# A change to a kernel

A Trainium2 kernel in Tile. Each change is traced through the code before it is run; then its result is given, and at the end why.

## The reference

~~~python
import jax, jax.numpy as jnp
from jax import lax
import numpy as np
D_MODEL = 1024
BATCH = 1
SEQ = 1024
DEPTH = 1
D_MIX = D_MODEL
D_CONV = D_MIX // 2
CONV_GROUPS = 8
CONV_GROUP_DIM = D_CONV // CONV_GROUPS
CONV_WIDTH = 3
GDN_HEADS = 4
GDN_HEAD_DIM = (D_MIX - D_CONV) // GDN_HEADS
GDN_WIDTH = GDN_HEADS * GDN_HEAD_DIM
GDN_CONV_WIDTH = 4
GDN_CHUNK = 64
D_FF = 2816
NORM_EPS = 1e-6
D_IN_PROJ = 3 * D_CONV + 4 * GDN_WIDTH + 2 * GDN_HEADS
kernel_name = 'hybrid_conv_gdn_macaron'
def rmsnorm(x, w, eps=NORM_EPS):
    xf = x.astype(jnp.float32)
    y = xf * lax.rsqrt(jnp.mean(xf * xf, axis=-1, keepdims=True) + eps)
    return (y * w.astype(jnp.float32)).astype(x.dtype)
def l2norm(x, eps=NORM_EPS):
    return x * lax.rsqrt(jnp.sum(x * x, axis=-1, keepdims=True) + eps)
def swiglu_ffn(x, w_in, w_out):
    gate, up = jnp.split(x @ w_in, 2, axis=-1)
    return (jax.nn.silu(gate) * up) @ w_out
def causal_depthwise_conv(x, w):
    K, C = w.shape
    return lax.conv_general_dilated(
        x, w[:, None, :].astype(x.dtype), window_strides=(1,), padding=[(K - 1, 0)],
        dimension_numbers=('NWC', 'WIO', 'NWC'), feature_group_count=C)
def short_conv_mixer(b_gate, c_gate, h, conv_w, out_gain):
    y = b_gate * causal_depthwise_conv(c_gate * h, conv_w)
    bsz, t, _ = y.shape
    y = rmsnorm(y.reshape(bsz, t, CONV_GROUPS, CONV_GROUP_DIM),
                out_gain.reshape(CONV_GROUPS, CONV_GROUP_DIM))
    return y.reshape(bsz, t, D_CONV)
def gated_delta_rule_chunked(q, k, v, g, beta):
    bsz, t, nh, dk = q.shape
    dv = v.shape[-1]
    c = GDN_CHUNK
    n = t // c
    q = q * (dk ** -0.5)
    to_chunks = lambda a: a.reshape(bsz, n, c, nh, a.shape[-1]).transpose(0, 3, 1, 2, 4)
    q, k, v = to_chunks(q), to_chunks(k), to_chunks(v)
    beta = beta.reshape(bsz, n, c, nh).transpose(0, 3, 1, 2)
    g = jnp.cumsum(g.reshape(bsz, n, c, nh).transpose(0, 3, 1, 2), axis=-1)
    k_beta = k * beta[..., None]
    v_beta = v * beta[..., None]
    causal = jnp.tril(jnp.ones((c, c), dtype=bool))
    strict = jnp.tril(jnp.ones((c, c), dtype=bool), -1)
    gdiff = g[..., :, None] - g[..., None, :]
    decay = jnp.exp(jnp.where(causal, gdiff, -jnp.inf))
    lower = jnp.where(strict, jnp.einsum('bhncd,bhnsd->bhncs', k_beta, k) * decay, 0.0)
    rhs = jnp.concatenate([v_beta, k_beta * jnp.exp(g)[..., None]], axis=-1)
    sol = lax.linalg.triangular_solve(lower, rhs, left_side=True, lower=True, unit_diagonal=True)
    u, w = sol[..., :dv], sol[..., dv:]
    attn_intra = jnp.where(causal, jnp.einsum('bhncd,bhnsd->bhncs', q, k) * decay, 0.0)
    q_dec = q * jnp.exp(g)[..., None]
    k_dec = k * jnp.exp(g[..., -1:] - g)[..., None]
    g_last = jnp.exp(g[..., -1])
    xs = tuple(jnp.moveaxis(a, 2, 0) for a in (q_dec, k_dec, u, w, attn_intra, g_last))
    def step(state, inp):
        q_c, k_c, u_c, w_c, a_c, gl = inp
        v_new = u_c - jnp.einsum('bhck,bhkv->bhcv', w_c, state)
        o_c = jnp.einsum('bhck,bhkv->bhcv', q_c, state) + jnp.einsum('bhcs,bhsv->bhcv', a_c, v_new)
        state = state * gl[..., None, None] + jnp.einsum('bhck,bhcv->bhkv', k_c, v_new)
        return state, o_c
    s0 = jnp.zeros((bsz, nh, dk, dv), jnp.float32)
    _, o = lax.scan(step, s0, xs)
    return o.transpose(1, 0, 3, 2, 4).reshape(bsz, t, nh, dv)
def gated_deltanet_mixer(q, k, v, z, b, a, conv_w, A_log, dt_bias, norm_w):
    bsz, t, _ = q.shape
    qkv = jax.nn.silu(causal_depthwise_conv(jnp.concatenate([q, k, v], axis=-1), conv_w))
    q, k, v = jnp.split(qkv.astype(jnp.float32), 3, axis=-1)
    heads = lambda a_: a_.reshape(bsz, t, GDN_HEADS, GDN_HEAD_DIM)
    q, k, v = l2norm(heads(q)), l2norm(heads(k)), heads(v)
    beta = jax.nn.sigmoid(b.astype(jnp.float32))
    g = -jnp.exp(A_log.astype(jnp.float32)) * jax.nn.softplus(a.astype(jnp.float32) + dt_bias.astype(jnp.float32))
    o = gated_delta_rule_chunked(q, k, v, g, beta)
    o = rmsnorm(o, norm_w) * jax.nn.silu(heads(z).astype(jnp.float32))
    return o.reshape(bsz, t, GDN_WIDTH).astype(z.dtype)
def setup_inputs(seed: int = 0) -> dict:
    key = jax.random.key(seed)
    ks = jax.random.split(key, 20)
    nrm = lambda k_, shape, fan_in: jax.random.normal(k_, shape, jnp.float32) * (fan_in ** -0.5)
    gain = lambda k_, shape: 1.0 + 0.05 * jax.random.normal(k_, shape, jnp.float32)
    L = DEPTH
    return {
        'x': jax.random.normal(ks[0], (BATCH, SEQ, D_MODEL), jnp.float32),
        'ffn1_norm': gain(ks[1], (L, D_MODEL)),
        'ffn1_w_in': nrm(ks[2], (L, D_MODEL, 2 * D_FF), D_MODEL),
        'ffn1_w_out': nrm(ks[3], (L, D_FF, D_MODEL), D_FF),
        'mix_norm': gain(ks[4], (L, D_MODEL)),
        'w_mix_in': nrm(ks[5], (L, D_MODEL, D_IN_PROJ), D_MODEL),
        'conv_short_w': nrm(ks[6], (L, CONV_WIDTH, D_CONV), CONV_WIDTH),
        'conv_out_norm': gain(ks[7], (L, D_CONV)),
        'gdn_conv_w': nrm(ks[8], (L, GDN_CONV_WIDTH, 3 * GDN_WIDTH), GDN_CONV_WIDTH),
        'gdn_A_log': jnp.log(jax.random.uniform(ks[9], (L, GDN_HEADS), jnp.float32, 1.0, 16.0)),
        'gdn_dt_bias': 1.0 + 0.1 * jax.random.normal(ks[10], (L, GDN_HEADS), jnp.float32),
        'gdn_out_norm': gain(ks[11], (L, GDN_HEAD_DIM)),
        'w_mix_out': nrm(ks[12], (L, D_MIX, D_MODEL), D_MIX),
        'ffn2_norm': gain(ks[13], (L, D_MODEL)),
        'ffn2_w_in': nrm(ks[14], (L, D_MODEL, 2 * D_FF), D_MODEL),
        'ffn2_w_out': nrm(ks[15], (L, D_FF, D_MODEL), D_FF),
        'final_norm': gain(ks[16], (D_MODEL,)),
    }
def reference(x, ffn1_norm, ffn1_w_in, ffn1_w_out, mix_norm, w_mix_in, conv_short_w, conv_out_norm,
              gdn_conv_w, gdn_A_log, gdn_dt_bias, gdn_out_norm, w_mix_out, ffn2_norm, ffn2_w_in,
              ffn2_w_out, final_norm):
    sizes = [D_CONV, D_CONV, D_CONV, GDN_WIDTH, GDN_WIDTH, GDN_WIDTH, GDN_WIDTH, GDN_HEADS, GDN_HEADS]
    splits = np.cumsum(sizes)[:-1].tolist()
    h = x
    for layer in range(DEPTH):
        h = h + 0.5 * swiglu_ffn(rmsnorm(h, ffn1_norm[layer]), ffn1_w_in[layer], ffn1_w_out[layer])
        u = rmsnorm(h, mix_norm[layer]) @ w_mix_in[layer]
        cb, cc, ch, gq, gk, gv, gz, gb, ga = jnp.split(u, splits, axis=-1)
        y_conv = short_conv_mixer(cb, cc, ch, conv_short_w[layer], conv_out_norm[layer])
        y_gdn = gated_deltanet_mixer(gq, gk, gv, gz, gb, ga, gdn_conv_w[layer], gdn_A_log[layer],
                                     gdn_dt_bias[layer], gdn_out_norm[layer])
        h = h + jnp.concatenate([y_conv, y_gdn], axis=-1) @ w_mix_out[layer]
        h = h + 0.5 * swiglu_ffn(rmsnorm(h, ffn2_norm[layer]), ffn2_w_in[layer], ffn2_w_out[layer])
    return rmsnorm(h, final_norm)
_drawn_inputs = setup_inputs
def setup_inputs(seed=0):
    import zlib
    import numpy as np
    out = dict(_drawn_inputs(seed))
    spreads = {}
    factors = {'gdn_A_log': 3.363, 'gdn_dt_bias': 8.0, 'gdn_out_norm': 3.82, 'ffn2_norm': 3.404}
    for name, (base, spread) in spreads.items():
        noise = np.random.default_rng([zlib.crc32(name.encode()), seed]).standard_normal(out[name].shape)
        drawn = base * np.exp(spread * noise) if base else spread * noise
        out[name] = __import__('jax').numpy.asarray(drawn.astype(out[name].dtype))
    for name, factor in factors.items():
        out[name] = (out[name] * factor).astype(out[name].dtype)
    return out
~~~

## The kernel

This version passes the check below. Parts that the changes do not touch are left out, as marked.

~~~python
from contextlib import ExitStack
import concourse.bass as bass
import concourse.tile as tile
from concourse import mybir
from concourse._compat import with_exitstack
F32 = mybir.dt.float32
F32R = mybir.dt.float32r
AF = mybir.ActivationFunctionType
ALU = mybir.AluOpType
P = 128
D = 1024
T = 1024
KT = D // P
KH = KT // 2
HALF = 512
NH = T // HALF
FF = 2816
NJ = FF // P
NK = NJ // 2
HEADS = 4
C = 128
NCH = T // C
CPH = NCH // NH
EPS = 1e-6
SLOTS = 56
RAWS = 8
WBUFS = 7
TEMPS = 16
# ... lines 29 to 35 stand in the diff
C_PN = C_IND + 2
C_PP = C_PN + 8
NCONST = C_PP + 8
V_N = {"ffn1": 0, "mix": 8, "ffn2": 16, "final": 24}
V_CS = 32
V_CO = V_CS + 12
V_GC = V_CO + 4
V_AL = V_GC + 48
V_DT = V_AL + 4
V_GN = V_DT + 4
NVEC = V_GN + 1
@with_exitstack
def tile_hybrid(
    ctx: ExitStack,
    tc: tile.TileContext,
    xT: bass.AP,
    xtok: bass.AP,
    w1_in: bass.AP,
    w1_out: bass.AP,
    w_qkv: bass.AP,
    w_ba: bass.AP,
    w_z: bass.AP,
    w_cv: bass.AP,
    w_mo: bass.AP,
    w2_in: bass.AP,
    w2_out: bass.AP,
    cst: bass.AP,
    eye: bass.AP,
    vec: bass.AP,
    out: bass.AP,
):
    nc = tc.nc
    PS = bass.MemoryType.PSUM
    const = ctx.enter_context(tc.tile_pool(name="const", bufs=1))
    dram = ctx.enter_context(tc.tile_pool(name="dram", bufs=1, space=bass.MemoryType.DRAM))
# ... lines 71 to 92 left out
    tasks, done_to = [], [0, 0, 0]
    def task(run=None, prep=None, load=None):
        tasks.append((load, prep, run))
    def run_tasks(to=None, between=None):
        to = len(tasks) if to is None else to
        while done_to[2] < to:
            stage = 2
            if done_to[1] < min(done_to[2] + AHEAD_PREP + 1, len(tasks)):
                stage = 0 if done_to[0] < min(done_to[1] + AHEAD_LOAD - AHEAD_PREP + 1, len(tasks)) else 1
            f = tasks[done_to[stage]][stage]
            done_to[stage] += 1
            if f is not None:
                f()
            if stage < 2:
                continue
            if between is not None:
                between()
# ... lines 110 to 140 left out
    def later(n, f):
        queue.append((count[0] + n, f))
    def tick():
        count[0] += 1
        due = [f for n, f in queue if n <= count[0]]
        queue[:] = [e for e in queue if e[0] > count[0]]
        for f in due:
            f()
    def mm3(ps, whi, wlo, xhi, xlo, start, stop):
# ... lines 150 to 152 left out
        tick()
# ... lines 154 to 157 left out
    class Norm:
        def __init__(self, hh, bank="ps"):
            self.hh, self.acc, self.rb, self.bank, self.waiting = hh, None, None, bank, []
# ... lines 161 to 167 left out
        def factor(self, total):
            ms = const.tile([P, 4], F32, name="ms", tag="ms", bufs=2)
            nc.vector.tensor_scalar(out=ms, in0=total, scalar1=1.0 / D, scalar2=EPS, op0=ALU.mult, op1=ALU.add)
            self.rs = const.tile([P, 4], F32, name="rs", tag="rs", bufs=4)
            nc.gpsimd.tensor_tensor(out=self.rs, in0=ms, in1=pneg[:, 0:4], op=ALU.pow)
# ... lines 173 to 188 left out
        def spread(self, pinned=True):
            self.rb = psum(self.bank)
            for b in range(4):
                ins = nc.tensor.matmul(out=self.rb[:, b * P:(b + 1) * P],
                                       lhsT=self.rs[:, b:b + 1].broadcast_to([P, P]),
# ... lines 194 to 197 left out
        def after(self, n, m):
            later(n, self.reduce)
            later(n + m, self.spread)
        def then(self, f):
            if self.rb is None:
                self.waiting.append(f)
            else:
                f()
    class Blocks:
# ... lines 207 to 212 left out
        def norm1(self, rb, d):
            hd_ = self.h[0][d]
            nc.vector.scalar_tensor_tensor(out=hd_, in0=hd_, scalar=self.gain(d), in1=rb,
                                           op0=ALU.mult, op1=ALU.mult)
        def split1(self, d):
            self.b["A11" if d < KH else "A12"][d % KH] = split(self.h[0][d], slot)
        def begin2(self, k):
            h2 = self.h[1]
            tc.keep_in_program_order(
                nc.scalar.activation(out=h2[k], in_=h2[k], func=AF.Copy, scale=self.gain(k)))
            nc.vector.scalar_tensor_tensor(out=h2[k], in0=h2[k + KH], scalar=self.gain(k + KH), in1=h2[k],
                                           op0=ALU.mult, op1=ALU.add)
        def sums(self, part, rb):
            h, b = self.h, self.b
            if part == 0:
                for k in range(KH):
                    s1, s2 = h[1][k], h[0][k]
                    nc.vector.tensor_tensor(out=s1, in0=s1, in1=rb, op=ALU.mult)
                    nc.vector.tensor_tensor(out=s2, in0=s2, in1=s1, op=ALU.subtract)
                    b["S1"][k] = split(s1, slot)
                    b["nS2"][k] = split(s2, slot)
            if part == 1:
                for k in range(KH):
                    a22, s2 = h[1][k + KH], h[0][k]
                    nc.vector.scalar_tensor_tensor(out=a22, in0=a22, scalar=self.gain(k + KH), in1=rb,
                                                   op0=ALU.mult, op1=ALU.mult)
                    s4 = temp(F32, "s4")
                    self.s4.append(s4)
                    pool_tt(s4, h[0][k + KH], s2, ALU.add)
                    nc.vector.tensor_tensor(out=s2, in0=s2, in1=a22, op=ALU.add)
                    b["S3"][k] = split(s2, slot)
            if part == 2:
                for k in range(KH):
                    b["A22"][k] = split(h[1][k + KH], slot)
                for k in range(KH):
                    b["S4"][k] = split(self.s4[k], slot)
    class Pair:
        def __init__(self, x, srcs, first, done):
            self.x, self.srcs, self.first, self.done = x, srcs, first, done
# ... lines 252 to 271 left out
        def run_p2(self):
            prod(self.x_ps, self.w.pop("B21"), self.x.b["A12"], False)
            self.done("C11", self.first(self.x_ps))
# ... lines 275 to 300 left out
                self.u2 = temp4(F32, "u2")
                nc.vector.tensor_tensor(out=inner(self.u2), in0=self.y, in1=inner(self.p1), op=ALU.add)
            def run_p5():
                self.z = psum()
                prod(self.z, self.w.pop("T1"), self.x.b["S1"], True)
            def run_p7():
                prod(self.y, self.w.pop("T3"), self.x.b["S3"], False)
                c = temp4(F32, "c22")
                nc.vector.tensor_tensor(out=inner(c), in0=self.y, in1=inner(self.p1), op=ALU.add)
                nc.vector.tensor_tensor(out=inner(c), in0=self.z, in1=inner(c), op=ALU.add)
                self.done("C22", c)
            def run_p4():
                prod(self.y, self.w.pop("T4"), self.x.b["A22"], False)
                nc.vector.tensor_tensor(out=inner(self.p1), in0=self.y, in1=inner(self.p1), op=ALU.add)
                self.done("C21", self.p1)
            def run_p3():
                prod(self.z, self.w.pop("B22"), self.x.b["S4"], False)
                nc.vector.tensor_tensor(out=inner(self.u2), in0=self.z, in1=inner(self.u2), op=ALU.add)
                self.done("C12", self.u2)
            yield run_p6, prep_p6, lambda: self.get("B11", "B12", "B22")
            yield run_p5, lambda: self.ready("T1", t["T1"])
            yield run_p7, lambda: self.tsum("T3", r["B22"], r["B12"], ALU.subtract)
            yield run_p4, lambda: self.tsum("T4", r["B21"], t["T2"], ALU.add), lambda: self.get("B21")
            yield run_p3, lambda: self.ready("B22")
    def all_pairs(pairs, x, norm2, between={}):
        norm2.then(lambda: x.sums(0, norm2.rb))
        for a in (0, 2):
            products = list(zip(*(p.body() for p in pairs[a:a + 2])))
            if a == 0:
                for one, two in zip(*products[:2]):
                    task(None, one[1], one[2])
                    task(None, two[1])
                for k in range(KH):
# ... lines 334 to 345 stand in the diff
            body = list(pairs[i].body())
            if EARLY <= i + 1 < len(pairs):
                body[2:2] = [pairs[i + 1].head1()]
                body[4:4] = [pairs[i + 1].head2()]
            for t in body:
                task(*t)
    def gate_pair(x, w_in, j, gs, store):
        t = {}
        def first(ps):
            c = temp4(F32, "c11")
            nc.scalar.activation(out=c[:, 3:HALF + 3], in_=ps, func=AF.Silu)
            return c
        def done(n, tile_):
            t[n] = tile_[:, 3:HALF + 3]
            if n == "C21":
                nc.scalar.activation(out=t[n], in_=t[n], func=AF.Silu)
            other = {"C11": "C12", "C12": "C11", "C21": "C22", "C22": "C21"}[n]
            if other in t:
                hf = 0 if n in ("C11", "C12") else 1
                g = t["C12"] if hf == 0 else t["C22"]
                nc.vector.tensor_tensor(out=g, in0=g, in1=t["C21" if hf else "C11"], op=ALU.mult)
                gs[j, hf] = g
                store(j, hf)
        return Pair(x, (w_in[j, 0], w_in[j, 1]), first, done)
    G_BLOCKS = ("A11", "A12", "A22", "S1", "nS2", "S3", "S4")
    def ffn_in(x, norms, w_in, name, start=None):
        gs = {}
        g_dr = {n: [dram.tile([P, HALF], F32, name=f"{name}{n}{k}") for k in range(NK)] for n in G_BLOCKS}
        def put(n, k, g):
            nc.sync.dma_start(out=g_dr[n][k], in_=g)
        def store(j, hf):
            k = j // 2
            if hf == 0:
# ... lines 379 to 381 left out
            if j % 2 and (j, 0) in gs and (j, 1) in gs:
# ... lines 383 to 389 left out
                for i, args in enumerate((("S1", a21, a22, ALU.add), ("nS2", a11, None, ALU.subtract),
                                          ("S3", a11, a21, ALU.subtract), ("S4", a12, None, ALU.add))):
                    later(8 + 5 * i, lambda args=args: make(*args))
# ... lines 393 to 399 left out
    def early_heads(pairs):
        for p in pairs:
            task(*p.head1())
        for p in pairs:
            task(*p.head2())
    def ffn_out(acc, fill, g_dr, w_out, t1_done, t2_done, by_tile=False):
# ... lines 406 to 410 left out
        def step(banks, a, b, k, start, held=None):
# ... lines 412 to 432 left out
            def run():
                if start and k == 0:
                    banks[:] = [psum() for _ in range(KH)]
# ... lines 436 to 441 left out
            if held is None:
                task(run, ready, loads)
            else:
                held.append(one)
                task(None, ready, loads)
        def product(banks, a, b, start, *to, then=None, after=None, by_tile=False):
            held = []
            for k in range(NK):
                step(banks, a, b, k, start, held if by_tile and k >= NK - KH else None)
                if KH <= k < KT:
                    for tile_ in {"A11": ((0, k - KH),), "A12": ((1, k - KH),), "nS2": ((0, k), (1, k))}.get(a, ()):
                        task(lambda tile_=tile_: fill(*tile_))
            def add(ds=range(KH)):
                for d in ds:
# ... lines 456 to 459 left out
                    if then is not None:
                        then(d)
                if after is not None:
                    after()
            if not by_tile:
                task(add)
                return
            for d in range(KH):
                task(lambda d=d: [one(d, i == KH - 1) for i, one in enumerate(held)] and add([d]))
# ... lines 469 to 473 left out
        product(ba, "S1", "T1", False, "C12", "C22", after=t1_done)
        product(bb, "S3", "T3", True, "C21", "C22", then=lambda d: t2_done(d + KH))
        product(ba, "A22", "T4", True, "C21", then=t2_done, by_tile=by_tile)
    def scoped(stack, name, temps=0):
        scope["sb"] = stack.enter_context(tc.tile_pool(name=name, bufs=1))
        scope["ps"] = stack.enter_context(tc.tile_pool(name=name + "ps", bufs=1, space=PS))
        scope["temp"] = lambda dt, n: scope["sb"].tile([P, HALF + 4], dt, name=n, tag="t", bufs=temps)
    def residual(src):
        tiles = [[None] * KT for _ in range(NH)]
# ... lines 483 to 486 left out
    h = [[slot(F32, "h") for d in range(KT)] for hf in range(NH)]
    h_dr = [[dram.tile([P, HALF], F32, name=f"h_dr{hf}{d}") for d in range(KT)] for hf in range(NH)]
    with ExitStack() as stack:
# ... lines 490 to 502 left out
        def first_heads(pairs):
# ... lines 504 to 511 left out
            get_x(0, *range(KH, KT))
# ... lines 513 to 517 left out
            def first(k):
                x.norm1(norms[0].rb, k)
                x.split1(k)
# ... lines 521 to 528 left out
            for k in range(KH):
                first(k)
            rows2 = []
            def then():
                for d in range(KH, KT):
                    first(d)
                norms[1].by_tokens(rows2)
# ... lines 536 to 538 left out
            for k in range(KH):
                task(lambda k=k: run(k))
            task(*early[4].head1())
            task(*early[0].head2())
            task(None, then, lambda: rows2.extend(by_tokens(1)))
            task(*early[1].head2())
            task(None, None, lambda: get_x(1, 0, 4, 1, 5))
            task(*early[2].head2())
            task(norms[1].spread, then2, lambda: get_x(1, 2, 6, 3, 7))
            task(*early[3].head2())
            task(*early[4].head2())
        g_dr = ffn_in(x, norms, w1_in, "f1", first_heads)
        acc, fill = residual([[xT[hf, d] for d in range(KT)] for hf in range(NH)])
        xm = Blocks(acc, "mix")
        nm = [Norm(acc[hf]) for hf in range(NH)]
        def t1_done():
            for d in range(KT):
                nm[0].square(d)
                nc.sync.dma_start(out=h_dr[0][d], in_=acc[0][d])
            nm[0].after(14, 4)
            def go():
                for d in range(KT):
                    xm.norm1(nm[0].rb, d)
                    xm.split1(d)
            nm[0].then(go)
# ... lines 564 to 569 left out
        task(lambda: nm[1].after(8, 4))
        rb2 = const.tile([P, HALF], F32, name="rb2")
        nm[1].then(lambda: nc.scalar.copy(out=rb2, in_=nm[1].rb))
        wba = const.tile([P, 12, 8], F32, name="wba")
        nc.sync.dma_start(out=wba[:, 0:KT, :], in_=w_ba)
        nc.vector.tensor_tensor(out=wba[:, KT:12, :], in0=wba[:, KH:KT, :], in1=wba[:, 0:KH, :], op=ALU.subtract)
# ... lines 576 to 579 left out
        def project_ba(hf):
            pb = psum()
            parts = ([(0, "A11"), (KH, "A12")], [(0, "S1"), (KT, "A22")])[hf]
# ... lines 583 to 587 left out
            later(10, lambda: finish_ba(hf, bas))
# ... lines 589 to 606 left out
        def gates():
            nc.scalar.activation(out=ch(beta), in_=ba[:, :, 0:4], func=AF.Exp, scale=-1.0)
# ... lines 609 to 625 left out
            poly = small("poly")
            nc.vector.tensor_scalar(out=poly, in0=s2, scalar1=1.0 / 15, scalar2=1.0 / 13, op0=ALU.mult, op1=ALU.add)
            for n in (11, 9, 7, 5, 3, 1):
                nc.vector.tensor_tensor(out=poly, in0=poly, in1=s2, op=ALU.mult)
                nc.vector.tensor_scalar(out=poly, in0=poly, scalar1=1.0 / n, scalar2=None, op0=ALU.add)
            nc.vector.tensor_tensor(out=poly, in0=poly, in1=ut, op=ALU.mult)
            nc.vector.tensor_scalar(out=ya, in0=ya, scalar1=0.0, scalar2=None, op0=ALU.max)
            nc.vector.scalar_tensor_tensor(out=gcol, in0=poly, scalar=2.0, in1=ya, op0=ALU.mult, op1=ALU.add)
            nc.vector.tensor_scalar(out=gcol, in0=gcol, scalar1=-1.0, scalar2=None, op0=ALU.mult)
            nc.vector.tensor_tensor(out=ch(gcol), in0=ch(gcol),
                                    in1=ealog.unsqueeze(1).broadcast_to([P, NCH, HEADS]), op=ALU.mult)
        qkv_dr = [[dram.tile([P, HEADS, HALF], F32, name=f"qkv_dr{g}{hf}") for hf in range(NH)] for g in range(3)]
        v_dr = [dram.tile([P, HALF + 3], F32, name=f"v_dr{n}") for n in range(HEADS)]
        u_dr = [dram.tile([P, HALF + 3], F32, name=f"u_dr{n}") for n in range(12)]
        def conv4(n, hf, u, acc):
            wc = V_GC + 4 * n
            nc.scalar.activation(out=acc, in_=u[:, 3:HALF + 3], func=AF.Copy, scale=vcol(wc + 3))
            for i in range(3):
                nc.vector.scalar_tensor_tensor(out=acc, in0=u[:, i:i + HALF], scalar=vcol(wc + i), in1=acc,
                                               op0=ALU.mult, op1=ALU.add)
            nc.scalar.activation(out=acc, in_=acc, func=AF.Silu)
            nc.sync.dma_start(out=qkv_dr[n // HEADS][hf][:, n % HEADS, :], in_=acc)
        def qkv_pair(n):
            us = {}
            def first(ps):
                u = temp4(F32, "u")
                nc.scalar.copy(out=u[:, 3:HALF + 3], in_=ps)
                return u
            def done(name, tile_):
                us[name] = tile_
                i = int(name[2]) - 1
                t1, t2 = (us.get(f"C{hf}{i + 1}") for hf in (1, 2))
                if t1 is not None and t2 is not None:
# ... lines 659 to 665 stand in the diff
            return Pair(xm, (w_qkv[n], w_qkv[n + 1]), first, done)
        pairs = [qkv_pair(n) for n in (4, 6, 0, 2, 8, 10)]
        early_heads(pairs[:EARLY])
        all_pairs(pairs, xm, nm[1], {0: lambda: project_ba(0), 2: lambda: project_ba(1)})
        order = [w_z[t] for t in range(HEADS)] + [w_cv[i * 4 + t] for t in range(4) for i in (1, 2, 0)]
        loaded, ahead = [], []
        def load_unit():
            if order:
                src = order.pop(0)
                loaded.append([load(src[:, i * HALF:(i + 1) * HALF]) for i in range(2)])
        def get_unit():
            if loaded:
                ahead.append([wsplit(r) for r in loaded.pop(0)])
        n_qkv = len(tasks)
        task(None, get_unit, load_unit)
        task(None, None, load_unit)
        run_tasks(n_qkv)
    z_dr = [dram.tile([P, HEADS, HALF], F32, name=f"z_dr{hf}") for hf in range(NH)]
    y_dr = [[[dram.tile([P, 2, HALF], F32, name=f"y_dr{part}{hf}{pr}") for pr in range(2)]
             for hf in range(NH)] for part in range(2)]
    with ExitStack() as stack:
        scoped(stack, "mx")
        mx = scope["sb"]
        def halo(dt, name):
            return mx.tile([P, HALF + 4], dt, name=name, tag="halo", bufs=3)
        scope["temp"] = halo
        a21 = []
        for k in range(KH):
            r = tt_tile("h21")
            nc.sync.dma_start(out=r, in_=h_dr[1][k])
            nc.vector.scalar_tensor_tensor(out=r, in0=r, scalar=xm.gain(k), in1=rb2, op0=ALU.mult, op1=ALU.mult)
            a21.append(split(r, slot))
        xs_all = [xm.b["A11"] + xm.b["A12"], a21 + xm.b["A22"]]
        gd_tiles = [slot(F32, "gd") for _ in range(22)]
        ring, used = {"r0": [slot(F32R, "r0") for _ in range(2)]}, {}
# ... lines 701 to 751 left out
        def compact(a):
            return lambda t, r, *_: a[rows(r), t * BLK:(t + 1) * BLK]
# ... lines 754 to 761 left out
        def build(c):
# ... lines 763 to 767 left out
            for part in (ghi, glo):
                r = gt_tile("r0")
                nc.gpsimd.tensor_tensor(out=heads(r), in0=over_heads(le), in1=along(cols(part, c).bitcast(F32)),
# ... lines 771 to 923 left out
        def scan(c):
# ... lines 925 to 957 left out
            while not z_done:
                next(rest)
            nc.sync.dma_start(out=heads(zt), in_=z_dr[hf][:, :, ts])
            ot = gt_tile("ot", 1)
            oss = col("oss")
            for t in range(HEADS):
                junk = mx.tile([P, P], F32, name="junk", tag="junk", bufs=1)
                nc.scalar.activation(out=junk, in_=po[:, t * P:(t + 1) * P], func=AF.Square,
                                     accum_out=oss[:, t:t + 1])
            nc.vector.tensor_tensor(out=oss, in0=oss, in1=qn2, op=ALU.mult)
            nc.vector.tensor_scalar(out=oss, in0=oss, scalar1=EPS, scalar2=None, op0=ALU.add)
            fac = col("fac")
            nc.gpsimd.tensor_tensor(out=fac, in0=oss, in1=pneg[:, 0:HEADS], op=ALU.pow)
            nc.vector.tensor_tensor(out=fac, in0=fac, in1=qn, op=ALU.mult)
            for t in range(HEADS):
                sl = slice(t * P, (t + 1) * P)
                nc.scalar.activation(out=ot[:, sl], in_=po[:, sl], func=AF.Copy, scale=fac[:, t:t + 1])
            yield
            yield
            pyt = flip(ot)
            yt = zt
            nc.vector.scalar_tensor_tensor(out=yt, in0=pyt, scalar=vcol(V_GN), in1=zt, op0=ALU.mult, op1=ALU.mult)
            for pr_ in range(2):
                nc.sync.dma_start(out=y_dr[1][hf][pr_][:, :, ts], in_=heads(yt)[:, 2 * pr_:2 * pr_ + 2, :])
            yield
        def conv_norm(acc, t, hf):
            sq = mx.tile([P, HALF], F32, name="sq", tag="cs", bufs=3)
            nc.scalar.activation(out=sq, in_=acc, func=AF.Square)
            def reduce():
                pc2 = psum("mm")
                for b in range(4):
                    nc.tensor.matmul(out=pc2[:, 2 * b:2 * b + 2], lhsT=sq[:, b * P:(b + 1) * P], rhs=ind2,
                                     start=True, stop=True)
                ms = mx.tile([P, 8], F32, name="cms", tag="cms", bufs=2)
                nc.vector.tensor_scalar(out=ms, in0=pc2[:, 0:8], scalar1=1.0 / 64, scalar2=EPS,
# ... lines 993 to 999 stand in the diff
                rb = psum("mm")
                for b in range(4):
                    nc.tensor.matmul(out=rb[:, b * P:(b + 1) * P], lhsT=rw[:, b * P:(b + 1) * P],
                                     rhs=ident, start=True, stop=True)
                nc.vector.scalar_tensor_tensor(out=acc, in0=acc, scalar=vcol(V_CO + t), in1=rb,
                                               op0=ALU.mult, op1=ALU.mult)
                nc.sync.dma_start(out=y_dr[0][hf][t // 2][:, t % 2, :], in_=acc)
            later(7, reduce)
        z_done = []
        def unit_steps(evac):
            w = ahead.pop(0)
            load_unit()
            get_unit()
            for hf in range(NH):
                ps = psum("mm")
                for k in range(KT):
                    wk, ks = w[k // KH], slice(k % KH * P, (k % KH + 1) * P)
                    mm3(ps, wk[0][:, ks], wk[1][:, ks], *xs_all[hf][k], k == 0, k == KT - 1)
                    if k < KT - 1:
                        yield
                evac(hf, ps)
                yield
        def z_steps():
            for t in range(HEADS):
                def evac(hf, ps):
                    s = mx.tile([P, HALF], F32, name="s", tag="cs", bufs=3)
                    nc.scalar.activation(out=s, in_=ps, func=AF.Silu)
                    nc.sync.dma_start(out=z_dr[hf][:, t, :], in_=s)
                yield from unit_steps(evac)
            z_done.append(True)
        def conv_steps():
            for t in range(4):
                ccs, us, accs = [], [], []
                def evac_c(hf, ps):
                    cc = mx.tile([P, HALF], F32, name="cc", tag="cs", bufs=3)
                    nc.scalar.copy(out=cc, in_=ps)
                    ccs.append(cc)
                def evac_h(hf, ps):
                    u = halo(F32, "u")
                    if hf == 0:
                        nc.vector.memset(u[:, 0:2], 0.0)
                    else:
                        nc.vector.tensor_copy(out=u[:, 0:2], in_=us[0][:, HALF:HALF + 2])
                    nc.vector.tensor_tensor(out=u[:, 2:HALF + 2], in0=ps, in1=ccs[hf], op=ALU.mult)
                    us.append(u)
                    wc = V_CS + 3 * t
                    acc = mx.tile([P, HALF], F32, name="acc", tag="acc", bufs=3)
                    nc.scalar.activation(out=acc, in_=u[:, 2:HALF + 2], func=AF.Copy, scale=vcol(wc + 2))
                    for i in range(2):
                        nc.vector.scalar_tensor_tensor(out=acc, in0=u[:, i:i + HALF], scalar=vcol(wc + i), in1=acc,
                                                       op0=ALU.mult, op1=ALU.add)
                    accs.append(acc)
                def evac_b(hf, ps):
                    nc.vector.tensor_tensor(out=accs[hf], in0=ps, in1=accs[hf], op=ALU.mult)
                    conv_norm(accs[hf], t, hf)
                for evac in (evac_c, evac_h, evac_b):
                    yield from unit_steps(evac)
        def others():
# ... lines 1058 to 1064 stand in the diff
                yield
                conv4(n, hf, u, mx.tile([P, HALF], F32, name="cv", tag="acc", bufs=3))
                yield
        late = late_convs()
        rest = others()
        owed = [0.0]
        def pump(n):
            owed[0] += n
            while owed[0] >= 1:
                owed[0] -= 1
                if next(rest, rest) is rest:
                    tick()
        def pipeline(gens, lag):
            gens, live = list(gens), []
            while gens or live:
                if gens and (not live or live[-1][1] >= lag):
                    live.append([gens.pop(0), 0])
                for e in list(live):
                    if next(e[0], live) is live:
                        live.remove(e)
                    else:
                        e[1] += 1
                        yield
        scanned = set()
        def inverse_and_scan(c):
            if c == CPH:
                for _ in side:
                    pass
            yield from finish(c)
            yield from scan(c)
            scanned.add(c)
        def drive(main, n_main, side, n_side):
            for _ in main:
                pump(n_main)
                for _ in range(n_side):
                    next(side, None)
        def second_half():
            for _ in pipeline([build(c) for c in (6, 7)], 6):
                pump(PACE[1])
                yield
            solving = solve(1)
            for _ in solving:
                next(solving, None)
# ... lines 1108 to 1117 stand in the diff
        side = solve(0)
        drive(pipeline([build(c) for c in (4, 5)], 3), PACE[0], side, 3)
        for _ in side:
            pass
        rings(qT=2, kT=1, vT=1, v=1, dec=1, kd=1, lt=1, eb=1, kg=2, qg=2, vs=2, kds=2, at=2, lts=1, zt=1, ot=1)
        side = second_half()
        scans = pipeline([inverse_and_scan(c) for c in range(NCH)], 5)
        while CPH - 1 not in scanned:
# ... lines 1126 to 1133 stand in the diff
        norms2 = [Norm(h2[0], "mm"), Norm(h2[1])]
        def mix_out(part, hf, also=None):
            bank = "mm"
            ys, w = [], {}
            def loads(u):
                if u == 0:
                    ys[:] = [load(y_dr[part][hf][k // 2][:, k % 2, :]) for k in range(4)]
                w[u] = [load(w_mo[part, u][:, i * HALF:(i + 1) * HALF]) for i in range(2)]
            def ready(u):
                if u == 0:
                    ys[:] = [split(y, slot) for y in ys]
                w[u] = [wsplit(r) for r in w[u]]
                if part == 0:
                    for d in (2 * u, 2 * u + 1):
                        h2[hf][d] = slot(F32, "h2")
                        tc.keep_in_program_order(nc.scalar.dma_start(out=h2[hf][d], in_=h_dr[hf][d]))
            def run(u, dd):
                d = 2 * u + dd
                ps = psum(bank)
                for k in range(4):
                    wk, sl = w[u][k // 2], slice((k % 2 * 2 + dd) * P, (k % 2 * 2 + dd + 1) * P)
                    mm3(ps, wk[0][:, sl], wk[1][:, sl], *ys[k], k == 0, k == 3)
                hn = h2[hf][d]
                nc.vector.tensor_tensor(out=hn, in0=ps, in1=hn, op=ALU.add)
                if part == 1:
                    norms2[hf].square(d, nc.vector if hf else None)
                    nc.sync.dma_start(out=h2_dr[hf][d], in_=hn)
                    if hf == 1 and d >= KH:
                        x2.begin2(d - KH)
            for u in range(4):
                task(lambda u=u: run(u, 0), lambda u=u: ready(u), lambda u=u: loads(u))
                task(lambda u=u: run(u, 1), also and (lambda u=u: also(u)))
        run_tasks()
        for n in range(6):
            tick()
            next(scans)
        mix_out(0, 0)
        mix_out(1, 0)
        task(lambda: norms2[0].after(8, 4))
        norms2[0].then(lambda: [x2.norm1(norms2[0].rb, d) for d in range(KT)])
        mix_out(0, 1)
        def between():
            for _ in range(2):
                next(scans, None)
        run_tasks(len(tasks), between)
        for _ in scans:
            pass
        while queue:
            tick()
        mix_out(1, 1, lambda u: [x2.split1(d) for d in (2 * u, 2 * u + 1)])
        n_mix = len(tasks)
        task(lambda: norms2[1].after(8, 4))
        g_dr = ffn_in(x2, norms2, w2_in, "f2")
        run_tasks(n_mix)
    with ExitStack() as stack:
        scoped(stack, "f2", TEMPS)
        acc, fill = residual(h2_dr)
        last = [Norm(acc[hf]) for hf in range(NH)]
        def pre_scaled(d):
            return d % 3 == 1
        def gain(hf, d):
            a = acc[hf][d]
            nc.scalar.activation(out=a, in_=a, func=AF.Copy, scale=vcol(V_N["final"] + d))
        def scale_out(hf, cut=slice(0, HALF)):
            rb = temp(F32, "rbs")
            nc.scalar.copy(out=rb[:, cut], in_=last[hf].rb[:, cut])
            for d in range(KT):
                a = acc[hf][d][:, cut]
                if pre_scaled(d):
                    nc.gpsimd.tensor_tensor(out=a, in0=a, in1=rb[:, cut], op=ALU.mult)
                else:
                    nc.vector.scalar_tensor_tensor(out=a, in0=a, scalar=vcol(V_N["final"] + d),
                                                   in1=last[hf].rb[:, cut], op0=ALU.mult, op1=ALU.mult)
                (nc.scalar if hf and pre_scaled(d) else nc.sync).dma_start(out=out[hf, d][:, cut], in_=a)
        def out_t1():
            for d in range(KT):
                last[0].square(d)
            last[0].after(14, 4)
            last[0].then(lambda: [gain(0, d) for d in range(KT) if pre_scaled(d)] and scale_out(0))
        def out_t2(d):
            last[1].square(d, nc.vector)
            if pre_scaled(d):
                gain(1, d)
        ffn_out(acc, fill, g_dr, w2_out, out_t1, out_t2, by_tile=True)
        run_tasks()
        sums = psum()
        ms, rs = (const.tile([P, 4], F32, name=n) for n in ("last_ms", "last_rs"))
        for i in range(2):
            two = slice(2 * i, 2 * i + 2)
            for b in range(2 * i, 2 * i + 2):
                nc.tensor.matmul(out=sums[:, b:b + 1], lhsT=last[1].acc[:, b * P:(b + 1) * P], rhs=ones[:, 0:1],
                                 start=True, stop=True)
            nc.vector.tensor_scalar(out=ms[:, two], in0=sums[:, two], scalar1=1.0 / D, scalar2=EPS,
                                    op0=ALU.mult, op1=ALU.add)
            nc.gpsimd.tensor_tensor(out=rs[:, two], in0=ms[:, two], in1=pneg[:, two], op=ALU.pow)
        rbs = [psum() for _ in range(2)]
        for i in range(2):
            for b in range(2 * i, 2 * i + 2):
                nc.tensor.matmul(out=rbs[i][:, b * P:(b + 1) * P], lhsT=rs[:, b:b + 1].broadcast_to([P, P]),
                                 rhs=ident, start=True, stop=True)
            last[1].rb = rbs[i]
            scale_out(1, slice(2 * i * P, (2 * i + 2) * P))
        while queue:
            tick()
# ... lines 1238 to 1244 left out
def kernel(**inputs):
# ... lines 1246 to 1252 left out
    def w_in(w):
        w = w.reshape(KT, P, 2, NJ, P).transpose(3, 2, 1, 0, 4)
        return w.reshape(NJ, 2, P, KT * P)
    def col_tiles(w):
        n = w.shape[1] // P
        return w.reshape(KT, P, n, P).transpose(2, 1, 0, 3).reshape(n, P, KT * P)
# ... lines 1259 to 1266 left out
    arrays = {
        "xT": a["x"][0].T.reshape(KT, P, NH, HALF).transpose(2, 0, 1, 3),
# ... lines 1269 to 1272 left out
        "w_ba": wm[:, 3584:3592].reshape(KT, P, 8).transpose(1, 0, 2),
# ... lines 1274 to 1286 left out
    out = nc.dram_tensor("out_0_dram", (NH, KT, P, HALF), F32, kind="ExternalOutput").ap()
# ... lines 1288 to 1292 left out
~~~

## The check

Each version is built for the chip and then run in the instruction-level simulator with its race detector on. The run must end, and the outputs must be finite and agree with the reference within bounds. A version can fail by a data race, a semaphore race, a deadlock, NaN or inf, wrong values, a read of memory that it has not written, or a refusal by the build. The simulator fills memory that was never written with NaN and refuses most reads of bytes that still belong to an earlier tile. Tile gives a tile its slot at its first write; tiles of one tag take their slots in the order in which the code first writes them, while other ready work may be reordered; a deadlock over slots is found when the kernel is built. The race detector takes semaphore waits and drains, with what follows from them, as order. Queue order serves between TensorE's matmuls and transposes, except in the row-tile case below; on another engine it does not order a compute instruction's write after an earlier compute instruction's read, whatever the distance. It also counts as data races, when nothing orders them, two engines on one PSUM bank and 32-partition quadrant, reads included; two matmuls from different row tiles of one tiling mode into one bank and quadrant; and two Pool instructions in which different Q7 cores both read or both write the same 16 partitions, the cores being counted from each operand's start partition. A wait on an engine's compute instruction covers its earlier compute instructions. Most reads of SBUF or PSUM bytes last written under another tensor's name are refused, padding included.

## Change 1, to the kernel above

~~~diff
--- before.py
+++ after.py
@@ -29,7 +29,7 @@
 AHEAD_PREP, AHEAD_LOAD = 4, 9
 BLK = 32
 NB = C // BLK
-PACE = (2.8, 2.2)
+PACE = (2.7, 2.1)
 EARLY = 5
 C_ID, C_LE, C_GT, C_ONE = 0, 128, 256, 384
 C_IND = 512
@@ -334,12 +334,11 @@
                     task(lambda k=k: [p.both(k) for p in pairs[:2]])
             for n, two in enumerate(products):
                 if a == 0 and n == 1:
-                    task(None, lambda: norm2.then(lambda: x.sums(1, norm2.rb)))
+                    task(lambda: norm2.then(lambda: x.sums(2, norm2.rb)),
+                         lambda: norm2.then(lambda: x.sums(1, norm2.rb)))
                 if a > 0 or n > 1:
                     for t in two:
                         task(*t)
-                if a == 0 and n == 2:
-                    task(None, lambda: norm2.then(lambda: x.sums(2, norm2.rb)))
             if a in between:
                 task(between[a])
         for i in range(4, len(pairs)):
@@ -659,7 +658,7 @@
                     nc.scalar.copy(out=t2[:, 0:3], in_=t1[:, HALF:HALF + 3])
                     nc.sync.dma_start(out=u_dr[n + i], in_=t2[:, 0:HALF + 3])
                     nc.gpsimd.memset(t1[:, 0:3], 0.0)
-                    if n < 2 * HEADS:
+                    if n < 2 * HEADS + 2:
                         conv4(n + i, 0, t1, temp(F32, "cv"))
                     else:
                         nc.sync.dma_start(out=v_dr[n + i - 2 * HEADS], in_=t1[:, 0:HALF + 3])
@@ -993,7 +992,7 @@
                                         op0=ALU.mult, op1=ALU.add)
                 rs = mx.tile([P, 8], F32, name="crs", tag="crs", bufs=2)
                 nc.gpsimd.tensor_tensor(out=rs, in0=ms, in1=pneg[:, 0:8], op=ALU.pow)
-                later(6, lambda: scale(rs))
+                later(8, lambda: scale(rs))
             def scale(rs):
                 rw = mx.tile([P, HALF], F32, name="rw", tag="cs", bufs=3)
                 nc.scalar.copy(out=rw.rearrange("p (e i) -> p e i", i=64), in_=along(rs, 64))
@@ -1058,7 +1057,7 @@
             yield from z_steps()
             yield from conv_steps()
         def late_convs():
-            first = [(n, 0, v_dr[n - 8]) for n in (8, 9, 10, 11)]
+            first = [(n, 0, v_dr[n - 8]) for n in (10, 11)]
             for n, hf, src in first + [(n, 1, u_dr[n]) for n in (4, 5, 6, 7, 0, 1, 2, 3, 8, 9, 10, 11)]:
                 u = halo(F32, "u")
                 nc.sync.dma_start(out=u[:, 0:HALF + 3], in_=src)
@@ -1108,10 +1107,6 @@
                 yield
         rings(qT=3, kT=3, vT=3, v=2, dec=3, kd=2, lt=2, eb=2)
         builds = pipeline([build(c) for c in range(CPH)], 3)
-        for _ in range(6):
-            next(builds)
-            pump(PACE[0])
-            next(late), next(late)
         drive(builds, PACE[0], late, 1)
         for _ in late:
             pass
@@ -1126,8 +1121,10 @@
             next(scans)
             pump(PACE[1])
             next(side, None)
+        LEFT=[0]
         for _ in rest:
-            pass
+            LEFT[0]+=1
+        print('LEFT',LEFT)
         h2 = [[None] * KT for _ in range(NH)]
         h2_dr = [[dram.tile([P, HALF], F32, name=f"h2_dr{hf}{d}") for d in range(KT)] for hf in range(NH)]
         x2 = Blocks(h2, "ffn2")
~~~

### Trace

1. The hunks, in order.
 - `PACE` drops to (2.7, 2.1): fewer `rest` steps per pipeline step.
 - In `all_pairs`, `x.sums(2, ...)` moves from the prep of its own task (after n == 2) to the run of the task whose prep is `x.sums(1, ...)`. It touches `slot` tiles for A22 and S4 and the four `s4` temps.
 - `n < 2 * HEADS + 2`: pair n = 8 now convolves half 0 at once. This touches tag `t`, `qkv_dr[2][0]` and `v_dr`.
 - `later(8, ...)` in `conv_norm`: `rs` (tag `crs`, 2 bufs) and `acc` (tag `acc`, 3 bufs) live two ticks longer.
 - `late_convs`: `first` keeps only n = 10 and 11.
 - The six-step prelude with two `late` steps per build step goes.
 - A Python counter and a `print` surround the drain of `rest`.

2. `sums` order. Call the combined task s. `run_tasks` prepares task i before it runs task i-4, so prep(s) precedes run(s-4), and run(s) comes after prep(s+4). Before, sums(2) ran at prep(s+3), just ahead of run(s-1).
 - Is A22 or S4 read before it is split? A22 is first read by `run_p4` and S4 by `run_p3`. Both are run stages after s, so the blocks exist.
 - If `norm2.rb` is still None, `then` appends to `waiting`. The calls arrive as sums(0), sums(1), sums(2), so `self.s4` is filled before it is indexed, provided the hidden code drains the list in order.

3. Could the later release of the `s4` temps close a slot cycle? They now stay live across the preps of p4a and p4b and the last `both(k)`. The p4 prep is `self.tsum("T4", r["B21"], t["T2"], ALU.add)`, and `tsum` is left out. `both` and `prep_p6` are left out, so the total of 16 `t` slots cannot be formed. The four splits no longer precede run(s-1), but nothing printed in between waits on them. A small risk stays open.

4. Convolution of n = 8. `conv4(8 + i, 0, t1, temp(F32, "cv"))` reads `t1[:, 0:515]`. Columns 0 to 2 come from `nc.gpsimd.memset(t1[:, 0:3], 0.0)`, and 3 to 514 from the product tiles.
 - It writes `qkv_dr[2][0][:, 0, :]` and `[:, 1, :]`, since n // 4 = 2 and n % 4 is 0 or 1.
 - n = 10 still stores `v_dr[2]` and `v_dr[3]`, and `late_convs` reads `v_dr[n - 8]` at exactly 2 and 3. `v_dr[0]` and `v_dr[1]` are neither written nor read.
 - Pair 8 runs in the `range(4, len(pairs))` loop, with the two heads of pair 10 set between its tasks. Pairs 4 and 6 took the same temporaries two pairs at a time, so the new `cv` tiles meet lighter demand.

5. Are half-0 v rows complete when a build reads them? A late conv costs two `next` calls: load, then `conv4`.
 - Before: two calls per build step, four convs, eight calls, finished after build step 4.
 - Now: `drive` makes one call per step, two convs, four calls, again finished after build step 4. Its order (main step, pump, side) matches the removed loop.
 - A build read at step 5 or later sees all four heads, the same deadline as before.
 - Half 1 is closed by `for _ in late: pass` ahead of builds 4 and 5.

6. Tag `acc`. `z_steps` takes 4 × 2 × 8 = 64 rest steps, and each conv unit 16. For t = 0, accs are first written at steps 88 and 96, and `evac_b` comes at 104 and 112. Scale follows 7 + 8 ticks later, near 119 and 127. The next `evac_h` is at 136, so at most two are held and the third buffer serves `cv`. Tag `crs`: the hf 0 `rs` lives from c0+7 to c0+15, and the hf 1 reduce comes at c0+15, so two buffers suffice.

7. Tail of `conv_norm`: does `y_dr[0][0]` get its t = 3 write before `mix_out(0, 0)` loads it? Let c0 be the count at `evac_b` for t = 3, hf 0. Reduce fires at c0+7 and scale at c0+15 (before: c0+13). The hf 1 half adds eight `mm3` ticks, so `rest` ends at c0+8.
 - The printed loop then gives six ticks: `for n in range(6): tick(); next(scans)`, reaching c0+14. The old due time fitted with one tick spare; the new one misses by one.
 - `loads(0)` is issued before any run ticks, so in that case the load of k = 3 would precede the store in program order and take bytes never written.

8. Does the miss really occur? It needs `rest` to survive until the `LEFT` loop, and the six scan steps to hold no `mm3`. If `rest` runs out earlier inside `pump`, `if next(rest, rest) is rest: tick()` supplies at least one more tick, reaching c0+15 or beyond. `rest` holds 64 + 192 = 256 steps. The yields of `build`, `solve` and `finish` and most of `scan` are left out, so the pumped total cannot be formed. Lowering the pace takes about 4% off it, toward the bad side. This stays possible, not shown.

9. hf 1 of the same tail: scale is due at c0+23. `mix_out(0, 1)` loads `y_dr[0][1]` only after eight of the 16 run tasks of `mix_out(0, 0)` and `mix_out(1, 0)`, with four `mm3` ticks each. That closes.

10. `PACE` alone: z must exist before scan reads `z_dr`, and `while not z_done: next(rest)` closes it. `LEFT` and `print` emit no instruction.

11. Weighing. The ordering of half-0 v, the moved splits and the rings hold on the printed lines. The riskiest access is the load of `y_dr[0][0]` for t = 3, whose store has lost its tick margin. It is saved only by the `tick()` that `pump` gives once `rest` is exhausted, or by ticks inside the scans. If that saving is absent, the first failure would be a read of unwritten DRAM. Next comes slot pressure from the held `s4` temps. No printed line makes either certain, so a pass is the forecast, with real doubt.

Verdict before the run: it passes the check (chance of passing: 57 in 100).

### Result

The version produced NaN or inf.

~~~text
NonfiniteError: y_dr001_7254 has 65536 nan elements, 100%
~~~

## Trying a fix

Step 7 of the trace found this. `y_dr001` is part 0, half 0, pair 1; its 65536 NaN elements are 128 × 512, the t = 3 row. `later(8, ...)` stores it at c0+15, beyond six ticks, so the tail must supply ticks before `mix_out(0, 0)`.

~~~diff
--- before.py
+++ after.py
@@ -1165,4 +1165,6 @@
             tick()
             next(scans)
+        for n in range(2):
+            tick()
         mix_out(0, 0)
         mix_out(1, 0)
~~~

The count reaches at least c0+16, so the half 0 scale and its store at c0+15 precede the loads, with the old spare tick restored. The half 1 scale at c0+23 still precedes the loads of `mix_out(0, 1)`. The scans keep their step count. The new risk is slots: the half 1 reduce now stands before `mix_out` and takes an `mm` bank, as it does in steady state. A hidden slot deadlock is unlikely, since the failing version built. Chance of passing: 91 in 100.

The patched version passed the check.

The pass confirms that the missing ticks caused the NaN. It does not prove the other hunks singly, and the patched version was not run on a chip. The patch cures the order and keeps `later(8, ...)` and every other hunk; the two added ticks come with no scan step between them. "must supply ticks" is too strong: `later(6, ...)` would also do. The forecast's `mm` bank in steady state rests on the left-out `psum`.

## Why change 1 failed

The rule comes from the code and the check: a load must come after its store in program order. Tile orders accesses as the code writes them, so it cannot make an earlier load wait for a later store. Before the change, `later(6, ...)` fell one tick inside the six-tick margin. A chip would be harmed too: stale DRAM would enter the matmuls.

The trace in hindsight. Step 7 reached the cause with the right numbers. Step 8 then weakened it to "possible, not shown", and step 11 forecast a pass, resting on a rescue by `pump` or the scans that no step had established.

The printed code pointed the other way. `for _ in rest: pass` followed by exactly six ticks fits the old 7 + 6 chain with one tick spare, as if laid out for a `rest` that survives to the drain. The change lowered `PACE` and added a `LEFT` counter at that drain, and both go with leftover steps. A margin cut from +1 to −1 with only an unproved rescue should have carried the forecast.

Step 11 named the failing access rightly, a read of unwritten DRAM; the message shows it as NaN, because the fill is NaN.

Step 6 checked `acc` and `crs` but not the shared tag `cs`, which also holds `sq` and `rw`. The patched version keeps that delay and passes, so no fault came of it. The slot pressure suspected in step 3 is also absent there: the moved `sums` stays.

To carry over. When a delay in a tick-driven queue is lengthened, add up the whole chain of delays at the last producer and compare it with the ticks guaranteed before the first consumer's load is emitted. Count a tick that depends on a generator having already run out as absent until it is shown.
